# A change to a kernel

A Trainium2 kernel in raw Bass. Each change is traced through the code before it is run; then its result is given, and at the end why.

## The inputs

From the reference program:

~~~python
D_MODEL = 2048
BATCH = 1
SEQ = 256
DEPTH = 2
EXPAND = 2
W_MIX = EXPAND * D_MODEL
W_CONV = W_MIX // 2
CONV_GROUPS = 16
CONV_WIDTH = 3
N_RET_HEADS = 8
W_RET = W_MIX - W_CONV
RET_DV = W_RET // N_RET_HEADS
RET_DK = RET_DV // 2
W_QK = N_RET_HEADS * RET_DK
RET_CHUNK = 128
ROPE_THETA = 10000.0
NORM_EPS = 1e-6
W_IN_SPLITS = (W_CONV, W_CONV, W_CONV, W_CONV, W_QK, W_QK, W_RET, W_RET)
W_IN_TOTAL = sum(W_IN_SPLITS)
kernel_name = "hybrid_shortconv_retention_parallel_heads"
_drawn_inputs = setup_inputs
def setup_inputs(seed: int = 0) -> dict:
    key = jax.random.key(seed)
    ks = jax.random.split(key, 12)
    f32 = jnp.float32
    x = jax.random.normal(ks[0], (BATCH, SEQ, D_MODEL), f32)
    c = jax.random.normal(ks[1], (BATCH, D_MODEL), f32)
    offset = jax.random.randint(ks[2], (BATCH, 1), 0, 1024, dtype=jnp.int32)
    positions = jnp.arange(SEQ, dtype=jnp.int32)[None, :] + offset
    norm_pre = 1.0 + 0.05 * jax.random.normal(ks[3], (DEPTH, D_MODEL), f32)
    norm_post = 1.0 + 0.05 * jax.random.normal(ks[4], (DEPTH, D_MODEL), f32)
    w_ada = 0.1 * D_MODEL ** -0.5 * jax.random.normal(ks[5], (DEPTH, D_MODEL, 3 * D_MODEL), f32)
    b_ada = 0.01 * jax.random.normal(ks[6], (DEPTH, 3 * D_MODEL), f32)
    w_in = D_MODEL ** -0.5 * jax.random.normal(ks[7], (DEPTH, D_MODEL, W_IN_TOTAL), f32)
    conv_w = CONV_WIDTH ** -0.5 * jax.random.normal(ks[8], (DEPTH, CONV_WIDTH, W_CONV), f32)
    gn_gain = 1.0 + 0.05 * jax.random.normal(ks[9], (DEPTH, W_RET), f32)
    w_out = W_MIX ** -0.5 * jax.random.normal(ks[10], (DEPTH, W_MIX, D_MODEL), f32)
    return {"x": x, "c": c, "positions": positions, "norm_pre": norm_pre, "norm_post": norm_post,
            "w_ada": w_ada, "b_ada": b_ada, "w_in": w_in, "conv_w": conv_w,
            "gn_gain": gn_gain, "w_out": w_out}
def setup_inputs(seed=0):
    import zlib
    import numpy as np
    out = dict(_drawn_inputs(seed))
    spreads = {}
    factors = {'norm_pre': 6.423, 'norm_post': 8.0, 'b_ada': 3.971, 'gn_gain': 200.0}
    for name, (base, spread) in spreads.items():
        noise = np.random.default_rng([zlib.crc32(name.encode()), seed]).standard_normal(out[name].shape)
        drawn = base * np.exp(spread * noise) if base else spread * noise
        out[name] = __import__('jax').numpy.asarray(drawn.astype(out[name].dtype))
    for name, factor in factors.items():
        out[name] = (out[name] * factor).astype(out[name].dtype)
    return out
~~~

## The kernel

This version passes the check below. Parts that the changes do not touch are left out, as marked.

~~~python
import math
from contextlib import ExitStack
import numpy as np
import concourse.bass as bass
from concourse import mybir
F32 = mybir.dt.float32
F32R = mybir.dt.float32r
I32 = mybir.dt.int32
ALU = mybir.AluOpType
ACT = mybir.ActivationFunctionType
P = 128
D = 2048
S = 256
LAYERS = 2
KT = D // P
NT = S // P
W_CONV = 2048
HEADS = 8
DK, DV = 128, 256
W_QK = HEADS * DK
CONV_K = 3
EPS = 1e-6
COL_GB, COL_GC, COL_U, COL_G = 0, W_CONV, 2 * W_CONV, 3 * W_CONV
COL_Q = 4 * W_CONV
COL_V = COL_Q + 2 * W_QK
COL_GR = COL_V + HEADS * DV
BLK = 512
TILES = BLK // P
CK = 4
GROUPS = KT // CK
SLOTS = 4
QK, VV, GC, UU, GB, GG, GR = range(7)
BLOCKS = 7
TURNS = 4
CH_TURN = BLOCKS * GROUPS
CH_OUT = (2 * D // (CK * P)) * (D // BLK)
OUT_CH = 2 * D // (CK * P)
CH_LAYER = TURNS * CH_TURN + CH_OUT
POOL_G = 3
SQUARE_ORDER = (0, 1, 3, 2)
LEAD = 4
COL = 32
ADA_START = 8
ADA_TURN = (3, 1)
Z_TURN = 26
Z_OUT = D // P
Z_LAYER = TURNS * Z_TURN + Z_OUT
LO_TURN = 24
LO_LAYER = TURNS * LO_TURN + Z_OUT
PRM_B, PRM_PRE, PRM_POST, PRM_GN, PRM_C, PRM_CW = 0, 96, 128, 160, 192, 208
PRM = 304
def ada_before(layer):
    n = ADA_TURN[layer] * GROUPS
    at = [0] * (CH_TURN + LEAD)
    for i in range(n):
        at[LEAD + 1 + (i * (CH_TURN - LEAD)) // n] += 1
    return at
def mod_points(layer):
    return (GC, GB, GR) if layer == 0 else (GR,)
def build(nc, x, c, positions, norm_pre, norm_post, w_ada, b_ada, w_in, conv_w, gn_gain, w_out,
          consts, decay, out):
    ctx = ExitStack()
    with ctx:
        def sb(name, shape, dt=F32):
            return ctx.enter_context(nc.sbuf_tensor(name, shape, dt))
        def sem(name):
            return ctx.enter_context(nc.semaphore(name))
        xT = sb("xT", [P, KT, S])
        H = sb("H", [P, KT, 2 * S], F32R)
        Y2 = sb("Y2", [P, KT, 2 * S], F32R)
        yr = sb("yr", [P, KT, S])
        stage = sb("stage", [P, SLOTS, CK, BLK])
# ... lines 73 to 76 left out
        bufC = sb("bufC", [P, 4, S])
        cu = sb("cu", [P, 4, S + 2])
        v_sb = sb("v_sb", [P, NT, 2 * DV])
        sg = sb("sg", [P, 4, S])
        p_sb = sb("p_sb", [P, 2, 3 * P])
        lo_sb = sb("lo_sb", [P, 2, S])
        dec = sb("dec", [P, 2, S])
        cos_t = sb("cos_t", [P, S])
        sin_t = sb("sin_t", [P, S])
        acc = sb("acc", [P, BLK])
# ... lines 87 to 94 left out
        c_cols = sb("c_cols", [P, KT, COL])
# ... lines 96 to 105 left out
        Z = [ctx.enter_context(nc.psum_tensor(f"Z{t}", [P, 2 * S], F32)) for t in range(4)]
        SC = [ctx.enter_context(nc.psum_tensor(f"SC{t}", [P, 2 * S], F32)) for t in range(2)]
        IN = [ctx.enter_context(nc.psum_tensor(f"IN{t}", [P, 2 * S], F32)) for t in range(2)]
        s_par = sem("params_loaded")
        s_x = sem("x_loaded")
        s_pos = sem("positions_loaded")
        s_dec = sem("decay_loaded")
        s_stage = [sem(f"stage_loaded{i}") for i in range(SLOTS)]
        s_k = [sem(f"k_columns_loaded{i}") for i in range(GROUPS)]
        s_used = sem("stage_used")
# ... lines 116 to 119 left out
        s_z = sem("z_free")
        s_swap = sem("qk_swapped")
        s_rope = sem("rope_done")
        s_sgr = sem("silu_gr_done")
        s_sc = sem("scores_done")
        s_p = sem("p_done")
        s_in = sem("inner_done")
        s_mv = sem("head_stats_done")
        s_rs = sem("head_rstd_done")
        s_yn = sem("heads_normalised")
        s_tr = sem("heads_transposed")
        s_yr = sem("yret_done")
# ... lines 132 to 139 left out
        s_acc = sem("ada_acc_done")
# ... lines 141 to 156 left out
        s_adapart = sem("ada_chunk_multiplied")
# ... lines 158 to 176 left out
        s_held = {e: sem(f"{e}_held") for e in ("sp", "dve", "pool")}
        block = ctx.enter_context(nc.Block())
        def hold(eng, name):
            eng.sem_inc(s_held[name], 1)
        class Steps:
            def __init__(self, eng, s):
                self.eng, self.s, self.n, self.turn, self.per = eng, s, 0, None, 0
            def then(self, ins):
                ins.then_inc(self.s, 1)
                self.n += 1
                self.last = self.n if self.turn is None else self.n + self.turn * self.per
            def wait(self):
                self.eng.wait_ge(self.s, self.last)
            def loop(self, turn, per):
                self.turn, self.per, self.at = turn, per, self.n
            def end(self, turns):
                assert self.n - self.at == self.per, (self.n - self.at, self.per)
                self.n += self.per * (turns - 1)
                self.turn = None
        def stage_pos(layer, j, w):
            base = ADA_START * GROUPS
            for earlier in range(layer):
                base += TURNS * (CH_TURN + ADA_TURN[earlier] * GROUPS) + CH_OUT
            return base + w + sum(ada_before(layer)[:w + 1]) + j * (CH_TURN + ADA_TURN[layer] * GROUPS)
        def out_pos(layer, nb, w):
            return stage_pos(layer, TURNS, 0) + OUT_CH * nb + w
        def ck(layer, j, w):
            return CH_LAYER * layer + w + j * CH_TURN
        def ck_out(layer, nb, w):
            return CH_LAYER * layer + TURNS * CH_TURN + w + nb * OUT_CH
        def z_at(layer, j, b):
            return 4 + Z_LAYER * layer + 4 * b - (2 if b > VV else 0) + j * Z_TURN
        def zlo_at(layer, j, b):
            return LO_LAYER * layer + 4 * b - (4 if b > VV else 0) + j * LO_TURN
        def z_out(layer, nb):
            return 4 + Z_LAYER * layer + TURNS * Z_TURN + nb * 4
        def zlo_out(layer, nb):
            return LO_LAYER * layer + TURNS * LO_TURN + nb * 4
        def ada_no(layer, j, m):
            return ADA_START + (TURNS * ADA_TURN[0] if layer else 0) + m + j * ADA_TURN[layer]
        def ada_bank(b):
            return SC[1] if b == GC else IN[1]
        def out_banks(g):
            return (Z[0:2], Z[2:4], SC, Z[0:2])[g]
        ADA_WHAT = (((0, 2), (1, 1), (1, 0)), ((1, 2),))
        @block.sync
        def _(sp):
            def load(slot, pos, dst, src, first=False):
                if not first:
                    sp.wait_ge(s_used, pos - SLOTS + 1)
                    hold(sp, "sp")
                sp.dma_start(dst, src).then_inc(s_stage[slot], 16)
            def rows(w, kc):
                return w[kc * CK * P:(kc + 1) * CK * P, :].rearrange("(a p) n -> p a n", p=P)
            sp.dma_start(ident[:, :], consts).then_inc(s_par, 16)
            pr = yr[:, :, :].rearrange("p t s -> p (t s)")
            for l in range(LAYERS):
# ... lines 234 to 239 left out
                sp.dma_start(bufA[48 * l:48 * l + 48, 2, 0:P],
                             conv_w[l, :, :].rearrange("k (r q) -> (k r) q", q=P)).then_inc(s_par, 16)
            sp.dma_start(bufA[96:112, 1, 0:P], c[0, :].rearrange("(r q) -> r q", q=P)).then_inc(s_par, 16)
            pos = 0
            for g in range(GROUPS):
                for part in (1, 0):
                    for kc in range(GROUPS):
                        col = part * D + g * BLK
                        if pos >= SLOTS:
                            sp.wait_ge(s_adapart, pos - SLOTS + 1)
                        load(pos % SLOTS, pos, stage[:, pos % SLOTS, :, :],
                             rows(w_ada[0, :, :], kc)[:, :, col:col + BLK], first=True)
                        if pos == SLOTS - 1:
                            for i in range(NT):
                                sp.dma_start(pr[:, i * D:(i + 1) * D], x[0, i * P:(i + 1) * P, :]).then_inc(s_x, 16)
                        pos += 1
            sp.wait_ge(s_adapart, GROUPS * ADA_START)
            sp.dma_start(dec[:, :, :], decay[0, :, :, :]).then_inc(s_dec, 16)
            for l in range(LAYERS):
                before = ada_before(l)
                with sp.Fori(0, TURNS) as j:
                    slot0 = stage_pos(l, 0, 0) % SLOTS
                    assert slot0 == 0
                    ada = 0
                    for w in range(CH_TURN):
                        for i in range(before[w]):
                            al, part = ADA_WHAT[l][ada // GROUPS]
                            rel = stage_pos(l, 0, w) - before[w] + i
                            p = stage_pos(l, j, w) - before[w] + i
                            load(rel % SLOTS, p, stage[:, rel % SLOTS, :, :],
                                 rows(w_ada[al, :, :], ada % GROUPS)[:, :, bass.ds(j * BLK + part * D, BLK)])
                            ada += 1
                        rel, p = stage_pos(l, 0, w), stage_pos(l, j, w)
                        b, kc = divmod(w, GROUPS)
                        dst = stage[:, rel % SLOTS, :, :]
                        src = rows(w_in[l, :, :], kc)
                        if b == QK:
                            sp.wait_ge(s_used, p - SLOTS + 1)
                            hold(sp, "sp")
                            sp.dma_start(dst[:, :, 0:2 * DK], src[:, :, bass.ds(j * 2 * DK + COL_Q, 2 * DK)])\
                                .then_inc(s_stage[rel % SLOTS], 16)
                            sp.dma_start(dst[:, :, 2 * DK:], src[:, :, bass.ds(j * 2 * DK + COL_Q + W_QK, 2 * DK)])\
                                .then_inc(s_k[kc], 16)
                        else:
                            col = {VV: COL_V, GR: COL_GR, GC: COL_GC, UU: COL_U, GB: COL_GB, GG: COL_G}[b]
                            load(rel % SLOTS, p, dst, src[:, :, bass.ds(j * BLK + col, BLK)])
                        if w == CH_TURN - 4:
                            sp.wait_ge(s_p, 2 * TURNS * l + 2 + 2 * j)
                            hold(sp, "sp")
                            sp.dma_start(dec[:, :, :], decay[bass.ds(j + 1, 1), :, :, :]
                                         .rearrange("o p h s -> p (o h) s")).then_inc(s_dec, 16)
                for kc in range(GROUPS):
                    sp.sem_inc(s_k[kc], 16)
                with sp.Fori(0, D // BLK) as nb:
# ... lines 294 to 296 left out
            for g in range(GROUPS):
                for i in range(NT):
                    sp.wait_ge(s_oc[i], g + 1)
                    sp.dma_start(out[0, i * P:(i + 1) * P, g * BLK:(g + 1) * BLK],
                                 stage[:, i, g, :]).then_inc(s_out, 16)
            sp.wait_ge(s_out, 16 * GROUPS * NT)
        @block.scalar
        def _(act):
            def split(slot, value, w, n, block=GROUPS):
                parity = w % 2
                act.wait_ge(s_stage[slot], value)
                for h in range(2):
                    act.wait_ge(s_pe, 4 * n + (4 if h or w % block == 1 else 2))
                    nc.scalar.copy(w_hi[:, 2 * parity + h, :, :],
                                   stage[:, slot, 2 * h:2 * h + 2, :]).then_inc(s_hi, 1)
            def z_low(pe, t, zlo, z):
                act.wait_ge(s_pe, pe)
                act.wait_ge(s_z, z)
                nc.scalar.copy(lo_sb[:, t % 2, :], Z[t][:, S:2 * S]).then_inc(s_zlo, 1)
            def ada_hi(k):
                act.wait_ge(s_acc, k + 1)
                act.wait_ge(s_mm, k)
                nc.scalar.copy(acc_hi[:, :], acc[:, :]).then_inc(s_ahi, 1)
            def x_squares(base, k):
                for i, g in enumerate(SQUARE_ORDER):
                    if k and g == POOL_G:
                        act.wait_ge(s_xp, k)
                    else:
                        act.wait_ge(s_xn, base + g + 1)
                    if i >= 2:
                        act.wait_ge(s_xsum, KT * k + 4 * (i - 1))
                    nc.scalar.activation((bufA, bufB)[i % 2][:, :, :], xT[:, 4 * g:4 * g + 4, :],
                                         ACT.Square).then_inc(s_xsq, 1)
            def h_hi(l, g):
                for t in range(4):
                    k = 4 * g + t
                    act.wait_ge(s_hf, KT * l + k + 1)
                    nc.scalar.activation(H[:, k, 0:S], (bufA, bufB)[g % 2][:, t, :], ACT.Identity,
                                         bias=mod[:, 48 * l + k:48 * l + k + 1]).then_inc(s_hhi, 1)
            act.dma_start(bufC[:, 0, :].bitcast(I32),
                          positions.rearrange("a s -> (a s)").partition_broadcast(P)).then_inc(s_pos, 16)
            act.wait_ge(s_tpc, 4)
            nc.scalar.activation(c_cols[:, :, 0], prm[:, PRM_C:PRM_C + KT], ACT.Silu).then_inc(s_cs, 1)
            nc.scalar.activation(c_silu[:, :], prm[:, PRM_C:PRM_C + KT], ACT.Silu).then_inc(s_cs, 1)
            for g in range(GROUPS):
                for i in range(2):
                    act.wait_ge(s_tp, 3 + 2 * g + i + 1)
                    nc.scalar.copy(xT[:, 4 * g + 2 * i:4 * g + 2 * i + 2, :],
                                   (SC, IN)[g % 2][i][:, :].rearrange("p (t s) -> p t s", t=2)).then_inc(s_xc, 1)
            act.wait_ge(s_xc, 2 * GROUPS)
            act.sem_inc(s_xn, GROUPS)
            def first_split(l, w):
                p = stage_pos(l, 0, w)
                act.wait_ge(s_k[w], 16 * ((TURNS + 1) * l + 1))
                split(p % SLOTS, 16 * (p // SLOTS + 1), w, ck(l, 0, w))
            x_squares(0, 0)
# ... lines 353 to 355 left out
            act.wait_ge(s_tab, 1)
            nc.scalar.activation(sin_t[:, :], bufC[:, 1, :], ACT.Sin).then_inc(s_sin, 1)
            nc.scalar.activation(cos_t[:, :], bufC[:, 1, :], ACT.Sin, scale=0.5).then_inc(s_sin, 1)
            for g in range(1, GROUPS):
                ada_hi(2 * g)
                ada_hi(2 * g + 1)
                if g == GROUPS - 1:
                    first_split(0, 0)
                h_hi(0, g)
            for l in range(LAYERS):
                before = ada_before(l)
                span = CH_TURN + ADA_TURN[l] * GROUPS
                if l:
                    for g in range(GROUPS):
                        h_hi(l, g)
                for w in range(1 if l == 0 else 2, LEAD):
                    first_split(l, w)
                with act.Fori(0, TURNS) as j:
                    seen = 0
                    for w in range(LEAD, CH_TURN + LEAD):
                        rel = stage_pos(l, 0, w)
                        if w >= CH_TURN:
                            act.wait_ge(s_k[w - CH_TURN], j * 16 + 16 * ((TURNS + 1) * l + 2))
                        split(rel % SLOTS, j * (16 * span // SLOTS) + 16 * (rel // SLOTS + 1), w, ck(l, j, w))
                        seen += before[w]
# ... lines 381 to 383 left out
                        if (b, w % GROUPS) == (GC, 3):
                            act.wait_ge(s_rs, TURNS * l + 1 + j)
                            for q in range(4):
                                ins = nc.scalar.activation(bufC[:, q, :], IN[q // 2][:, (q % 2) * DV:(q % 2 + 1) * DV],
                                                           ACT.Identity, bias=nb4[:, q:q + 1], scale=rs4[:, q:q + 1])
                            ins.then_inc(s_yn, 1)
                        if (b, w % GROUPS) == (GG, 3):
                            act.wait_ge(s_y, TURNS * l + 1 + j)
                            nc.scalar.copy(Y2[:, bass.ds(j * 4, 4), 0:S], bufC[:, :, :]).then_inc(s_yhi, 1)
                        if w % GROUPS:
                            continue
# ... lines 395 to 457 left out
        def _(dve):
            me = Steps(dve, s_vd)
            V = nc.vector
            def split(slot, parity, n, rest=None):
                for h in range(2):
                    dve.wait_ge(s_hi, 2 * n + h + 1)
                    ins = V.tensor_tensor(w_lo[:, 2 * parity + h, :, :], stage[:, slot, 2 * h:2 * h + 2, :],
                                          w_hi[:, 2 * parity + h, :, :].bitcast(F32), ALU.subtract)
                    ins.then_inc(s_lo, 1)
                if rest:
                    rest()
                dve.wait_ge(s_lo, 2 * n + 2)
                used(2 if rest else 1)
# ... lines 471 to 484 left out
            def ada_low(k):
                dve.wait_ge(s_ahi, k + 1)
                V.tensor_tensor(acc_lo[:, :], acc[:, :], acc_hi[:, :].bitcast(F32), ALU.subtract).then_inc(s_alo, 1)
            def used(count=1):
                dve.sem_inc(s_used, count)
            def mods(k, col, bank):
                dve.wait_ge(s_mm, k + 1)
                V.tensor_tensor(mod[:, bass.ds(col, 4)], ada_bank(bank)[:, 0:8:2], prm[:, bass.ds(col, 4)], ALU.add)\
                    .then_inc(s_mod, 1)
            def z_out_of(t, zlo, dst):
                dve.wait_ge(s_zlo, zlo)
                V.tensor_tensor(dst, Z[t][:, 0:S], lo_sb[:, t % 2, :], ALU.add).then_inc(s_z, 1)
            def rstd(k, bank):
                by_token = diag.rearrange("p (i q) -> p i q", i=NT)
                every = ident[:, 0:P].rearrange("p (o q) -> p o q", o=1).broadcast_to([P, NT, P])
                me.then(V.tensor_tensor(by_token, bank[:, 0:S].rearrange("p (i q) -> p i q", i=NT), every, ALU.mult))
                me.wait()
                me.then(V.tensor_reduce(var2[:, :], by_token, mybir.AxisListType.X, ALU.add))
                me.wait()
                me.then(V.tensor_scalar(var2[:, :], var2[:, :], 1.0 / D, EPS, ALU.mult, ALU.add))
                me.wait()
                dve.sem_inc(s_var, 1)
                dve.wait_ge(s_pow, k)
                for i in range(NT):
                    ins = V.tensor_scalar(diag[:, i * P:(i + 1) * P], ident[:, 0:P], rs2[:, i:i + 1], None, ALU.mult)
                ins.then_inc(s_diag, 1)
                dve.wait_ge(s_rt, k)
            def spread(bank):
                return bank[:, S:2 * S].rearrange("p (o s) -> p o s", o=1).broadcast_to([P, 4, S])
            def h_scale(l, g):
                gains = ga[:, 4 * g:4 * g + 4]
                me.then(V.scalar_tensor_tensor(gains, mod[:, 48 * l + KT + 4 * g:48 * l + KT + 4 * g + 4],
                                               1.0, prm[:, PRM_PRE + KT * l + 4 * g:PRM_PRE + KT * l + 4 * g + 4],
                                               ALU.add, ALU.mult))
                me.wait()
                for t in range(4):
                    k = 4 * g + t
                    V.scalar_tensor_tensor((bufA, bufB)[g % 2][:, t, :], xT[:, k, :], ga[:, k:k + 1], SC[0][:, S:2 * S],
                                           ALU.mult, ALU.mult).then_inc(s_hf, 1)
            def h_low(l, g):
                for t in range(4):
                    k = 4 * g + t
                    dve.wait_ge(s_hhi, KT * l + k + 1)
                    V.scalar_tensor_tensor(H[:, k, S:2 * S], (bufA, bufB)[g % 2][:, t, :], mod[:, 48 * l + k:48 * l + k + 1],
                                           H[:, k, 0:S].bitcast(F32), ALU.add, ALU.subtract).then_inc(s_h, 1)
# ... lines 530 to 546 left out
            for k in range(ADA_START):
                g, part = k // 2, 1 - k % 2
                dve.wait_ge(s_adapart, GROUPS * (k + 1))
                V.tensor_copy(acc[:, :], Z[2 + k % 2][:, :]).then_inc(s_acc, 1)
                ada_low(k)
                mods(k, KT * part + 4 * g, 1)
                if k == 1:
                    dve.wait_ge(s_xsum, KT)
                    rstd(1, SC[0])
                if k == ADA_START - 1:
                    split(stage_pos(0, 0, 0) % SLOTS, 0, ck(0, 0, 0))
                if part == 0:
                    dve.wait_ge(s_mod, k + 1)
                    h_scale(0, g)
                    h_low(0, g)
            for l in range(LAYERS):
                yhi0 = l * (TURNS + GROUPS)
                before = ada_before(l)
                span = CH_TURN + ADA_TURN[l] * GROUPS
                for w in range(1 if l == 0 else 2, LEAD):
                    split(stage_pos(l, 0, w) % SLOTS, w % 2, ck(l, 0, w))
                with dve.Fori(0, TURNS) as j:
                    me.loop(j, PER_TURN[l])
                    seen = 0
# ... lines 571 to 647 left out
                def out_block(nb, first=False, last=False):
                    for w in range(LEAD if first else 1, OUT_CH + (0 if last and l == LAYERS - 1 else 1)):
                        split(w % SLOTS, w % 2, ck_out(l, nb, w))
                        if first and w < LEAD + GROUPS:
                            q = 4 * (w - LEAD)
                            dve.wait_ge(s_yhi, yhi0 + TURNS + w - LEAD + 1)
                            V.tensor_tensor(H[:, q:q + 4, S:2 * S], yr[:, q:q + 4, :],
                                            H[:, q:q + 4, 0:S].bitcast(F32), ALU.subtract).then_inc(s_hr, 1)
                    for t in range(TILES):
                        z_out_of(t, zlo_out(l, nb) + t + 1,
                                 yr[:, bass.ds(nb * 4 + t, 1), :].rearrange("p o s -> p (o s)"))
# ... lines 659 to 687 left out
        def _(pool):
            me = Steps(pool, s_pd)
            G = nc.gpsimd
            def step(ins):
                me.then(ins)
                me.wait()
            def rstd(k):
                pool.wait_ge(s_var, k)
                G.tensor_tensor(rs2[:, :], var2[:, :], mhalf[:, 0:NT], ALU.pow).then_inc(s_pow, 1)
# ... lines 697 to 723 left out
            def all4(t):
                return t[:, :].rearrange("p (o s) -> p o s", o=1).broadcast_to([P, 4, S])
# ... lines 726 to 766 left out
        def _(pe):
            T = nc.tensor
            I = ident[:, 0:P]
            def order(tiles, last):
                if last:
                    return [(t, a) for t in range(tiles) for a in range(CK)]
                return [(t, 2 * h + a) for h in range(2) for t in range(tiles) for a in range(2)]
            def chunk(parity, n, kc, rhs, z, nk=GROUPS, h=None):
                for t, a in order(TILES, kc == nk - 1):
                    if kc == 0 and a == 0:
                        pe.wait_ge(s_z, z(t))
                    if t == 0 and a % 2 == 0:
                        pe.wait_ge(s_lo, 2 * n + a // 2 + 1)
                        if h is not None:
                            pe.wait_ge(s_h, h + CK * kc + a + 2)
                    wh = w_hi[:, 2 * parity + a // 2, a % 2, t * P:(t + 1) * P]
                    wl = w_lo[:, 2 * parity + a // 2, a % 2, t * P:(t + 1) * P]
                    act = rhs(CK * kc + a)
                    start = kc == 0 and a == 0
                    stop = kc == nk - 1 and a == CK - 1
                    if start:
                        T.matmul(Z[t][:, :], wh, act, start=True, stop=False)
                    ins = T.matmul(Z[t][:, 0:S], wl, act[:, 0:S], start=False, stop=False)
                    if not start:
                        ins = T.matmul(Z[t][:, :], wh, act, start=False, stop=stop)
                    if kc == nk - 1 and a == CK - 1:
                        ins.then_inc(s_pe, 1)
                    elif kc < nk - 1 and a % 2 and t == TILES - 1:
                        ins.then_inc(s_pe, 2)
            def v_chunk(parity, n, kc, z):
                for i, a in order(NT, kc == GROUPS - 1):
                    if kc == 0 and a == 0:
                        pe.wait_ge(s_z, z(i))
                    if i == 0 and a % 2 == 0:
                        pe.wait_ge(s_lo, 2 * n + a // 2 + 1)
                    wh = w_hi[:, 2 * parity + a // 2, a % 2, :]
                    wl = w_lo[:, 2 * parity + a // 2, a % 2, :]
                    hh = H[:, CK * kc + a, i * P:(i + 1) * P]
                    hl = H[:, CK * kc + a, S + i * P:S + (i + 1) * P]
                    T.matmul(Z[i][:, :], hh, wh, start=kc == 0 and a == 0, stop=False)
                    T.matmul(Z[i][:, :], hh, wl, start=False, stop=False)
                    ins = T.matmul(Z[i][:, :], hl, wh, start=False,
                                   stop=kc == GROUPS - 1 and a == CK - 1)
                    if kc == GROUPS - 1 and a == CK - 1:
                        ins.then_inc(s_pe, 2)
                    elif kc < GROUPS - 1 and a % 2 and i == NT - 1:
                        ins.then_inc(s_pe, 2)
            def ada_sum(k, b):
                pe.wait_ge(s_alo, k + 1)
                for t in range(TILES):
                    T.matmul(ada_bank(b)[:, 2 * t:2 * t + 2], acc_hi[:, t * P:(t + 1) * P], ones_r[:, :], start=True, stop=False)
                    ins = T.matmul(ada_bank(b)[:, 2 * t:2 * t + 2], acc_lo[:, t * P:(t + 1) * P], ones_r[:, :], start=False, stop=True)
                ins.then_inc(s_mm, 1)
            def spread(k, banks):
                pe.wait_ge(s_diag, k)
                for bank, done in zip(banks, (s_rt, s_rt2)):
                    T.matmul(bank[:, S:2 * S], ones[:, :], diag, start=True, stop=True).then_inc(done, 1)
            def keep_clock(n):
                for _ in range(n):
                    T.matmul(Z[0][:, 0:P], ones[:, :], ones[:, :], start=True, stop=True)
            def x_sum(k):
                for g in range(GROUPS):
                    pe.wait_ge(s_xsq, GROUPS * k + g + 1)
                    for t in range(4):
                        T.matmul(SC[0][:, 0:S], ones[:, :], (bufA, bufB)[g % 2][:, t, :], start=g == 0 and t == 0,
                                 stop=g == 3 and t == 3).then_inc(s_xsum, 1)
# ... lines 833 to 835 left out
            def x_transposes():
                pe.wait_ge(s_x, 32)
                rows = yr[:, :, :].rearrange("p t s -> p (t s)")
                for g in range(GROUPS):
# ... lines 840 to 845 left out
                                ins = T.transpose((SC, IN)[g % 2][i][:, q * S + tok * P:q * S + (tok + 1) * P],
                                                  rows[:, col:col + P], I)
                        ins.then_inc(s_tp, 1)
            pe.sem_inc(s_pe, 8)
            pe.wait_ge(s_tpc, 5)
            pe.wait_ge(s_cs, 2)
            for k in range(ADA_START):
                if k >= 2:
                    pe.wait_ge(s_acc, k - 1)
                for kc in range(GROUPS):
                    pe.wait_ge(s_stage[kc], 16 * (k + 1))
                    for a in range(CK):
                        ins = T.matmul(Z[2 + k % 2][COL * a:COL * (a + 1), :], c_cols[:, CK * kc + a, :], stage[:, kc, a, :],
                                       start=kc == 0, stop=kc == GROUPS - 1)
                    ins.then_inc(s_adapart, 1)
                    if (k, kc) == (3, 0):
                        spread(1, SC[:1])
# ... lines 863 to 867 left out
                    if k > 1:
                        pe.wait_ge(s_mod, k - 1)
                    ada_sum(k - 1, GR)
            pe.wait_ge(s_mod, ADA_START - 1)
            ada_sum(ADA_START - 1, GR)
            for l in range(LAYERS):
                with nc.Fori(0, TURNS, engines=(mybir.EngineType.PE,), hint_back_edge=True) as j:
                    for b in range(BLOCKS):
                        pb = b - 1 if b else GR
                        z0 = z_at(l, j, b) - (2 if pb == VV else 4)
                        for kc in range(GROUPS):
                            w = GROUPS * b + kc
                            z = lambda t: z0 + min(t + 1, 2 if pb == VV else 4)
                            if b == VV:
                                v_chunk(w % 2, ck(l, j, w), kc, z)
                            else:
                                chunk(w % 2, ck(l, j, w), kc, lambda k: H[:, k, :], z, h=KT * l if b == QK else None)
                        if b == VV:
                            pe.wait_ge(s_rope, TURNS * l + 1 + j)
                            pe.wait_ge(s_yr, 4 * TURNS * l + 4 + 4 * j)
                            for h in range(2):
                                q, k = bufC[:, h, :], bufC[:, 2 + h, :]
                                T.matmul(SC[h][:, 0:S], k[:, 0:P], q, start=True, stop=True)
                                T.matmul(SC[h][:, S:S + P], k[:, P:S], q[:, P:S], start=True, stop=True).then_inc(s_sc, 1)
                        if b == GC:
                            for h in range(2):
                                pe.wait_ge(s_p, 2 * TURNS * l + h + 1 + 2 * j)
                                pe.wait_ge(s_z, z_at(l, j, GC))
                                v0, v1 = (v_sb[:, i, h * DV:(h + 1) * DV] for i in range(NT))
                                T.matmul(IN[h][:, 0:DV], p_sb[:, h, 0:P], v0, start=True, stop=True)
                                T.matmul(IN[h][:, DV:2 * DV], p_sb[:, h, P:2 * P], v0, start=True, stop=False)
                                T.matmul(IN[h][:, DV:2 * DV], p_sb[:, h, 2 * P:3 * P], v1, start=False, stop=True)\
                                    .then_inc(s_in, 1)
                        if b == UU:
                            pe.wait_ge(s_yn, TURNS * l + 1 + j)
                            for h in range(2):
                                for e in range(2):
                                    for i in range(NT):
                                        ins = T.transpose(SC[h][:, e * S + i * P:e * S + (i + 1) * P],
                                                          bufC[:, 2 * h + i, e * P:(e + 1) * P], I)
                                ins.then_inc(s_tr, 1)
                        if b in mod_points(l):
                            ada_sum(ada_no(l, j, mod_points(l).index(b)), b)
                def src(k):
                    return Y2[:, k, :] if k < KT else H[:, k - KT, :]
                for nb in range(D // BLK):
                    if nb == 1:
                        pe.wait_ge(s_mod, ada_no(l, TURNS, 0))
                    for w in range(OUT_CH):
                        if nb == 0:
# ... lines 918 to 921 left out
                        chunk(w % 2, ck_out(l, nb, w), w, src, lambda t: z_out(l, nb) - 4 + t + 1, nk=OUT_CH)
                pe.wait_ge(s_opre, (D // BLK - 1) * (l + 1))
                for t in range(2):
                    T.matmul(IN[0][:, 0:S], ones[:, :], bufB[:, t, :], start=t == 0, stop=False)
# ... lines 926 to 949 left out
PER_TURN = [ADA_TURN[l] * GROUPS * CK + 4 + (CONV_K - 1) * TILES for l in range(LAYERS)]
FRONT = 3
CONV_STEPS = ((UU, 2), (GB, 0), (GB, 2))
# ... lines 953 to 961 left out
    dec = np.where(diff[None] >= 0, gamma[:, None, None] ** np.maximum(diff, 0)[None], 0.0) * DK ** -0.5
    dec = dec.reshape(TURNS, 2, P, S).transpose(0, 2, 1, 3)
    dec = np.concatenate([dec, dec[:1]])
    return cst, np.ascontiguousarray(dec.astype(np.float32))
_INS = ["x", "c", "positions", "norm_pre", "norm_post", "w_ada", "b_ada", "w_in", "conv_w", "gn_gain", "w_out"]
def kernel(**inputs):
# ... lines 968 to 971 left out
    for name in _INS:
        a = np.ascontiguousarray(inputs[name])
        arrays[f"in_{name}"] = a
        args.append(nc.dram_tensor(f"in_{name}", a.shape, mybir.dt.from_np(a.dtype), kind="ExternalInput").ap())
    for name, a in zip(("consts", "decay"), constants()):
        arrays[name] = a
        args.append(nc.dram_tensor(name, a.shape, F32, kind="ExternalInput").ap())
    args.append(nc.dram_tensor("out", (1, S, D), F32, kind="ExternalOutput").ap())
# ... lines 980 to 983 left out
~~~

## The check

Each version is built for the chip and then run in the instruction-level simulator with its race detector on. The run must end, and the outputs must be finite and agree with the reference within bounds. A version can fail by a data race, a semaphore race, a deadlock, NaN or inf, wrong values, a read of memory that it has not written, or a refusal by the build. The simulator fills memory that was never written with NaN and refuses most reads of bytes that still belong to an earlier tile. The race detector takes semaphore waits and drains, with what follows from them, as order. Queue order serves between TensorE's matmuls and transposes, except in the row-tile case below; on another engine it does not order a compute instruction's write after an earlier compute instruction's read, whatever the distance. It also counts as data races, when nothing orders them, two engines on one PSUM bank and 32-partition quadrant, reads included; two matmuls from different row tiles of one tiling mode into one bank and quadrant; and two Pool instructions in which different Q7 cores both read or both write the same 16 partitions, the cores being counted from each operand's start partition. A wait on an engine's compute instruction covers its earlier compute instructions. Most reads of SBUF or PSUM bytes last written under another tensor's name are refused, padding included.

## Change 1, to the kernel above

~~~diff
--- before.py
+++ after.py
@@ -198,6 +198,8 @@
             for earlier in range(layer):
                 base += TURNS * (CH_TURN + ADA_TURN[earlier] * GROUPS) + CH_OUT
             return base + w + sum(ada_before(layer)[:w + 1]) + j * (CH_TURN + ADA_TURN[layer] * GROUPS)
+        def start_pos(w):
+            return GROUPS * (ADA_START - LEAD + 1) + w * (GROUPS + 1)
         def out_pos(layer, nb, w):
             return stage_pos(layer, TURNS, 0) + OUT_CH * nb + w
         def ck(layer, j, w):
@@ -214,6 +216,8 @@
             return LO_LAYER * layer + TURNS * LO_TURN + nb * 4
         def ada_no(layer, j, m):
             return ADA_START + (TURNS * ADA_TURN[0] if layer else 0) + m + j * ADA_TURN[layer]
+        def row_bank(k):
+            return Z[2 + k] if k < 2 else (IN[0], SC[1])[k % 2]
         def ada_bank(b):
             return SC[1] if b == GC else IN[1]
         def out_banks(g):
@@ -240,54 +244,67 @@
                 sp.dma_start(bufA[48 * l:48 * l + 48, 2, 0:P],
                              conv_w[l, :, :].rearrange("k (r q) -> (k r) q", q=P)).then_inc(s_par, 16)
             sp.dma_start(bufA[96:112, 1, 0:P], c[0, :].rearrange("(r q) -> r q", q=P)).then_inc(s_par, 16)
+            def load_qk(l, j, kc, slot):
+                dst, src = stage[:, slot, :, :], rows(w_in[l, :, :], kc)
+                sp.dma_start(dst[:, :, 0:2 * DK], src[:, :, bass.ds(j * 2 * DK + COL_Q, 2 * DK)])\
+                    .then_inc(s_stage[slot], 16)
+                sp.dma_start(dst[:, :, 2 * DK:], src[:, :, bass.ds(j * 2 * DK + COL_Q + W_QK, 2 * DK)])\
+                    .then_inc(s_k[kc], 16)
             pos = 0
-            for g in range(GROUPS):
-                for part in (1, 0):
-                    for kc in range(GROUPS):
+            for k in range(ADA_START):
+                g, part = k // 2, 1 - k % 2
+                for kc in range(GROUPS + (1 if k >= ADA_START - LEAD else 0)):
+                    first_w = k - (ADA_START - LEAD)
+                    if pos >= SLOTS:
+                        if pos - SLOTS in [start_pos(w) for w in range(LEAD)]:
+                            sp.wait_ge(s_used, GROUPS * ADA_START + first_w)
+                        else:
+                            old = pos - SLOTS - sum(start_pos(w) < pos - SLOTS for w in range(LEAD))
+                            sp.wait_ge(s_adapart, old + 1)
+                    if kc == GROUPS:
+                        assert pos == start_pos(first_w)
+                        load_qk(0, 0, first_w, pos % SLOTS)
+                    else:
                         col = part * D + g * BLK
-                        if pos >= SLOTS:
-                            sp.wait_ge(s_adapart, pos - SLOTS + 1)
                         load(pos % SLOTS, pos, stage[:, pos % SLOTS, :, :],
                              rows(w_ada[0, :, :], kc)[:, :, col:col + BLK], first=True)
-                        if pos == SLOTS - 1:
-                            for i in range(NT):
-                                sp.dma_start(pr[:, i * D:(i + 1) * D], x[0, i * P:(i + 1) * P, :]).then_inc(s_x, 16)
-                        pos += 1
+                    if pos == SLOTS - 1:
+                        for i in range(NT):
+                            sp.dma_start(pr[:, i * D:(i + 1) * D], x[0, i * P:(i + 1) * P, :]).then_inc(s_x, 16)
+                    pos += 1
             sp.wait_ge(s_adapart, GROUPS * ADA_START)
             sp.dma_start(dec[:, :, :], decay[0, :, :, :]).then_inc(s_dec, 16)
+            def turn(l, j, first=0):
+                before = ada_before(l)
+                ada = 0
+                for w in range(first, CH_TURN):
+                    for i in range(before[w]):
+                        al, part = ADA_WHAT[l][ada // GROUPS]
+                        rel = stage_pos(l, 0, w) - before[w] + i
+                        p = stage_pos(l, j, w) - before[w] + i
+                        load(rel % SLOTS, p, stage[:, rel % SLOTS, :, :],
+                             rows(w_ada[al, :, :], ada % GROUPS)[:, :, bass.ds(j * BLK + part * D, BLK)])
+                        ada += 1
+                    slot, p = stage_pos(l, 0, w) % SLOTS, stage_pos(l, j, w)
+                    b, kc = divmod(w, GROUPS)
+                    if b == QK:
+                        sp.wait_ge(s_used, p - SLOTS + 1)
+                        hold(sp, "sp")
+                        load_qk(l, j, kc, slot)
+                    else:
+                        col = {VV: COL_V, GR: COL_GR, GC: COL_GC, UU: COL_U, GB: COL_GB, GG: COL_G}[b]
+                        load(slot, p, stage[:, slot, :, :],
+                             rows(w_in[l, :, :], kc)[:, :, bass.ds(j * BLK + col, BLK)])
+                    if w == CH_TURN - 4:
+                        sp.wait_ge(s_p, 2 * TURNS * l + 2 + 2 * j)
+                        hold(sp, "sp")
+                        sp.dma_start(dec[:, :, :], decay[bass.ds(j + 1, 1), :, :, :]
+                                     .rearrange("o p h s -> p (o h) s")).then_inc(s_dec, 16)
             for l in range(LAYERS):
-                before = ada_before(l)
-                with sp.Fori(0, TURNS) as j:
-                    slot0 = stage_pos(l, 0, 0) % SLOTS
-                    assert slot0 == 0
-                    ada = 0
-                    for w in range(CH_TURN):
-                        for i in range(before[w]):
-                            al, part = ADA_WHAT[l][ada // GROUPS]
-                            rel = stage_pos(l, 0, w) - before[w] + i
-                            p = stage_pos(l, j, w) - before[w] + i
-                            load(rel % SLOTS, p, stage[:, rel % SLOTS, :, :],
-                                 rows(w_ada[al, :, :], ada % GROUPS)[:, :, bass.ds(j * BLK + part * D, BLK)])
-                            ada += 1
-                        rel, p = stage_pos(l, 0, w), stage_pos(l, j, w)
-                        b, kc = divmod(w, GROUPS)
-                        dst = stage[:, rel % SLOTS, :, :]
-                        src = rows(w_in[l, :, :], kc)
-                        if b == QK:
-                            sp.wait_ge(s_used, p - SLOTS + 1)
-                            hold(sp, "sp")
-                            sp.dma_start(dst[:, :, 0:2 * DK], src[:, :, bass.ds(j * 2 * DK + COL_Q, 2 * DK)])\
-                                .then_inc(s_stage[rel % SLOTS], 16)
-                            sp.dma_start(dst[:, :, 2 * DK:], src[:, :, bass.ds(j * 2 * DK + COL_Q + W_QK, 2 * DK)])\
-                                .then_inc(s_k[kc], 16)
-                        else:
-                            col = {VV: COL_V, GR: COL_GR, GC: COL_GC, UU: COL_U, GB: COL_GB, GG: COL_G}[b]
-                            load(rel % SLOTS, p, dst, src[:, :, bass.ds(j * BLK + col, BLK)])
-                        if w == CH_TURN - 4:
-                            sp.wait_ge(s_p, 2 * TURNS * l + 2 + 2 * j)
-                            hold(sp, "sp")
-                            sp.dma_start(dec[:, :, :], decay[bass.ds(j + 1, 1), :, :, :]
-                                         .rearrange("o p h s -> p (o h) s")).then_inc(s_dec, 16)
+                if l == 0:
+                    turn(0, 0, first=LEAD)
+                with sp.Fori(1 if l == 0 else 0, TURNS) as j:
+                    turn(l, j)
                 for kc in range(GROUPS):
                     sp.sem_inc(s_k[kc], 16)
                 with sp.Fori(0, D // BLK) as nb:
@@ -346,7 +363,7 @@
             act.wait_ge(s_xc, 2 * GROUPS)
             act.sem_inc(s_xn, GROUPS)
             def first_split(l, w):
-                p = stage_pos(l, 0, w)
+                p = stage_pos(l, 0, w) if l else start_pos(w)
                 act.wait_ge(s_k[w], 16 * ((TURNS + 1) * l + 1))
                 split(p % SLOTS, 16 * (p // SLOTS + 1), w, ck(l, 0, w))
             x_squares(0, 0)
@@ -356,19 +373,19 @@
             act.wait_ge(s_tab, 1)
             nc.scalar.activation(sin_t[:, :], bufC[:, 1, :], ACT.Sin).then_inc(s_sin, 1)
             nc.scalar.activation(cos_t[:, :], bufC[:, 1, :], ACT.Sin, scale=0.5).then_inc(s_sin, 1)
-            for g in range(1, GROUPS):
-                ada_hi(2 * g)
-                ada_hi(2 * g + 1)
-                if g == GROUPS - 1:
-                    first_split(0, 0)
-                h_hi(0, g)
+            for k in range(2, ADA_START):
+                ada_hi(k)
+                if ADA_START - LEAD <= k < ADA_START - 1:
+                    first_split(0, k - (ADA_START - LEAD))
+                if k % 2:
+                    h_hi(0, k // 2)
             for l in range(LAYERS):
                 before = ada_before(l)
                 span = CH_TURN + ADA_TURN[l] * GROUPS
                 if l:
                     for g in range(GROUPS):
                         h_hi(l, g)
-                for w in range(1 if l == 0 else 2, LEAD):
+                for w in range(LEAD - 1 if l == 0 else 2, LEAD):
                     first_split(l, w)
                 with act.Fori(0, TURNS) as j:
                     seen = 0
@@ -547,14 +564,15 @@
             for k in range(ADA_START):
                 g, part = k // 2, 1 - k % 2
                 dve.wait_ge(s_adapart, GROUPS * (k + 1))
-                V.tensor_copy(acc[:, :], Z[2 + k % 2][:, :]).then_inc(s_acc, 1)
+                V.tensor_copy(acc[:, :], row_bank(k)[:, :]).then_inc(s_acc, 1)
                 ada_low(k)
+                if ADA_START - LEAD <= k < ADA_START - 1:
+                    w = k - (ADA_START - LEAD)
+                    split(start_pos(w) % SLOTS, w % 2, ck(0, 0, w))
                 mods(k, KT * part + 4 * g, 1)
                 if k == 1:
                     dve.wait_ge(s_xsum, KT)
                     rstd(1, SC[0])
-                if k == ADA_START - 1:
-                    split(stage_pos(0, 0, 0) % SLOTS, 0, ck(0, 0, 0))
                 if part == 0:
                     dve.wait_ge(s_mod, k + 1)
                     h_scale(0, g)
@@ -563,8 +581,8 @@
                 yhi0 = l * (TURNS + GROUPS)
                 before = ada_before(l)
                 span = CH_TURN + ADA_TURN[l] * GROUPS
-                for w in range(1 if l == 0 else 2, LEAD):
-                    split(stage_pos(l, 0, w) % SLOTS, w % 2, ck(l, 0, w))
+                for w in range(LEAD - 1 if l == 0 else 2, LEAD):
+                    split((stage_pos(l, 0, w) if l else start_pos(w)) % SLOTS, w % 2, ck(l, 0, w))
                 with dve.Fori(0, TURNS) as j:
                     me.loop(j, PER_TURN[l])
                     seen = 0
@@ -846,6 +864,43 @@
                                 ins = T.transpose((SC, IN)[g % 2][i][:, q * S + tok * P:q * S + (tok + 1) * P],
                                                   rows[:, col:col + P], I)
                         ins.then_inc(s_tp, 1)
+            def turn(l, j, first=0):
+                for b in range(BLOCKS):
+                    pb = b - 1 if b else GR
+                    z0 = z_at(l, j, b) - (2 if pb == VV else 4)
+                    for kc in range(first if b == QK else 0, GROUPS):
+                        w = GROUPS * b + kc
+                        z = lambda t: z0 + min(t + 1, 2 if pb == VV else 4)
+                        if b == VV:
+                            v_chunk(w % 2, ck(l, j, w), kc, z)
+                        else:
+                            chunk(w % 2, ck(l, j, w), kc, lambda k: H[:, k, :], z, h=KT * l if b == QK else None)
+                    if b == VV:
+                        pe.wait_ge(s_rope, TURNS * l + 1 + j)
+                        pe.wait_ge(s_yr, 4 * TURNS * l + 4 + 4 * j)
+                        for h in range(2):
+                            q, k = bufC[:, h, :], bufC[:, 2 + h, :]
+                            T.matmul(SC[h][:, 0:S], k[:, 0:P], q, start=True, stop=True)
+                            T.matmul(SC[h][:, S:S + P], k[:, P:S], q[:, P:S], start=True, stop=True).then_inc(s_sc, 1)
+                    if b == GC:
+                        for h in range(2):
+                            pe.wait_ge(s_p, 2 * TURNS * l + h + 1 + 2 * j)
+                            pe.wait_ge(s_z, z_at(l, j, GC))
+                            v0, v1 = (v_sb[:, i, h * DV:(h + 1) * DV] for i in range(NT))
+                            T.matmul(IN[h][:, 0:DV], p_sb[:, h, 0:P], v0, start=True, stop=True)
+                            T.matmul(IN[h][:, DV:2 * DV], p_sb[:, h, P:2 * P], v0, start=True, stop=False)
+                            T.matmul(IN[h][:, DV:2 * DV], p_sb[:, h, 2 * P:3 * P], v1, start=False, stop=True)\
+                                .then_inc(s_in, 1)
+                    if b == UU:
+                        pe.wait_ge(s_yn, TURNS * l + 1 + j)
+                        for h in range(2):
+                            for e in range(2):
+                                for i in range(NT):
+                                    ins = T.transpose(SC[h][:, e * S + i * P:e * S + (i + 1) * P],
+                                                      bufC[:, 2 * h + i, e * P:(e + 1) * P], I)
+                            ins.then_inc(s_tr, 1)
+                    if b in mod_points(l):
+                        ada_sum(ada_no(l, j, mod_points(l).index(b)), b)
             pe.sem_inc(s_pe, 8)
             pe.wait_ge(s_tpc, 5)
             pe.wait_ge(s_cs, 2)
@@ -855,7 +910,7 @@
                 for kc in range(GROUPS):
                     pe.wait_ge(s_stage[kc], 16 * (k + 1))
                     for a in range(CK):
-                        ins = T.matmul(Z[2 + k % 2][COL * a:COL * (a + 1), :], c_cols[:, CK * kc + a, :], stage[:, kc, a, :],
+                        ins = T.matmul(row_bank(k)[COL * a:COL * (a + 1), :], c_cols[:, CK * kc + a, :], stage[:, kc, a, :],
                                        start=kc == 0, stop=kc == GROUPS - 1)
                     ins.then_inc(s_adapart, 1)
                     if (k, kc) == (3, 0):
@@ -868,46 +923,16 @@
                     if k > 1:
                         pe.wait_ge(s_mod, k - 1)
                     ada_sum(k - 1, GR)
+                if ADA_START - LEAD <= k < ADA_START - 1:
+                    w = k - (ADA_START - LEAD)
+                    chunk(w % 2, ck(0, 0, w), w, lambda k: H[:, k, :], lambda t: t + 1, h=0)
             pe.wait_ge(s_mod, ADA_START - 1)
             ada_sum(ADA_START - 1, GR)
             for l in range(LAYERS):
-                with nc.Fori(0, TURNS, engines=(mybir.EngineType.PE,), hint_back_edge=True) as j:
-                    for b in range(BLOCKS):
-                        pb = b - 1 if b else GR
-                        z0 = z_at(l, j, b) - (2 if pb == VV else 4)
-                        for kc in range(GROUPS):
-                            w = GROUPS * b + kc
-                            z = lambda t: z0 + min(t + 1, 2 if pb == VV else 4)
-                            if b == VV:
-                                v_chunk(w % 2, ck(l, j, w), kc, z)
-                            else:
-                                chunk(w % 2, ck(l, j, w), kc, lambda k: H[:, k, :], z, h=KT * l if b == QK else None)
-                        if b == VV:
-                            pe.wait_ge(s_rope, TURNS * l + 1 + j)
-                            pe.wait_ge(s_yr, 4 * TURNS * l + 4 + 4 * j)
-                            for h in range(2):
-                                q, k = bufC[:, h, :], bufC[:, 2 + h, :]
-                                T.matmul(SC[h][:, 0:S], k[:, 0:P], q, start=True, stop=True)
-                                T.matmul(SC[h][:, S:S + P], k[:, P:S], q[:, P:S], start=True, stop=True).then_inc(s_sc, 1)
-                        if b == GC:
-                            for h in range(2):
-                                pe.wait_ge(s_p, 2 * TURNS * l + h + 1 + 2 * j)
-                                pe.wait_ge(s_z, z_at(l, j, GC))
-                                v0, v1 = (v_sb[:, i, h * DV:(h + 1) * DV] for i in range(NT))
-                                T.matmul(IN[h][:, 0:DV], p_sb[:, h, 0:P], v0, start=True, stop=True)
-                                T.matmul(IN[h][:, DV:2 * DV], p_sb[:, h, P:2 * P], v0, start=True, stop=False)
-                                T.matmul(IN[h][:, DV:2 * DV], p_sb[:, h, 2 * P:3 * P], v1, start=False, stop=True)\
-                                    .then_inc(s_in, 1)
-                        if b == UU:
-                            pe.wait_ge(s_yn, TURNS * l + 1 + j)
-                            for h in range(2):
-                                for e in range(2):
-                                    for i in range(NT):
-                                        ins = T.transpose(SC[h][:, e * S + i * P:e * S + (i + 1) * P],
-                                                          bufC[:, 2 * h + i, e * P:(e + 1) * P], I)
-                                ins.then_inc(s_tr, 1)
-                        if b in mod_points(l):
-                            ada_sum(ada_no(l, j, mod_points(l).index(b)), b)
+                if l == 0:
+                    turn(0, 0, first=LEAD - 1)
+                with nc.Fori(1 if l == 0 else 0, TURNS, engines=(mybir.EngineType.PE,), hint_back_edge=True) as j:
+                    turn(l, j)
                 def src(k):
                     return Y2[:, k, :] if k < KT else H[:, k - KT, :]
                 for nb in range(D // BLK):
~~~

### Trace

1. Hunks in order.
 - `start_pos(w)` is new: 4·(8−4+1)+5w = 20, 25, 30, 35.
 - `row_bank(k)` is new: Z[2], Z[3] for k = 0, 1, then IN[0] and SC[1] alternately.
 - sync prologue: the first four w_in chunks are interleaved into the w_ada loads, with new waits on `s_used` and `s_adapart`. `load_qk` and `turn` are factored out, layer 0 turn 0 is peeled from w = 4, and the Fori starts at 1.
 - scalar: `first_split` uses `start_pos`, and chunks 0..2 are split after `ada_hi(4..6)`.
 - vector: `acc` is copied from `row_bank(k)`, chunks 0..2 are split at k = 4..6, and chunk 3 before the loop.
 - tensor: `turn` is factored out; the start matmuls write `row_bank(k)`; `chunk` runs for w = 0..2 after k = 4..6; turn 0 is peeled from kc = 3.

2. sync positions, by hand. k = 0..3 take pos 0..15, slots 0..3 in order. k = 4 takes pos 16..19 in slots 0..3, then pos 20 = start_pos(0) in slot 0. k = 5 takes pos 21, 22, 23, 24 in slots 1, 2, 3, 0, then pos 25 in slot 1. k = 6 takes 26..29 in slots 2, 3, 0, 1, then 30 in slot 2. k = 7 takes 31..34 in slots 3, 0, 1, 2, then 35 in slot 3. The next is stage_pos(0,0,4) = 32+4+0 = 36, slot 0, since `ada_before` puts its first entry at index 5. The count joins up with the loop.

3. Waits of those loads. Pos 20 has pos−4 = 16, old = 16, so `s_adapart` ≥ 17, which is k = 4, kc = 0. Pos 21 needs 18, pos 22 needs 19, pos 23 needs 20. Pos 24 has pos−4 = 20, a start position, so it waits `s_used` ≥ 32+1 = 33. Pos 25 has pos−4 = 21, old = 20, so `s_adapart` ≥ 21. These formulas suppose that the tensor engine reads k = 5, kc = 0 from slot 1 (pos 21), as loaded.

4. Does the tensor engine read that slot? Its start loop keeps `pe.wait_ge(s_stage[kc], 16 * (k + 1))` and the moving operand `stage[:, kc, a, :]`. Only the output bank changed. For k ≤ 4, slot = kc and both agree: k = 4, kc = 3 waits `s_stage[3]` ≥ 80, pos 3, 7, 11, 15, 19. For k = 5, kc = 0 it waits `s_stage[0]` ≥ 96. Increments on slot 0 are pos 0, 4, 8, 12, 16 (80) and pos 20 through `load_qk` (96). So the wait is met by the w_in chunk, and the matmuls read q/k weights out of slot 0, while the w_ada chunk for kc = 0 lies in slot 1.

5. What orders this read against the next write of slot 0, pos 24? Pos 24 waits only `s_used` ≥ 33. `load(..., first=True)` adds no wait. The value 33 comes from `used()` in the vector engine's `split(start_pos(0) % SLOTS, 0, ck(0,0,0))`, after its subtracts. The start of `s_used` is in left-out lines, but it must stand at 32 for the stage_pos arithmetic of the loop (pos 36 waits 33 there), and in any case no tensor engine read is named in that wait.
 The tensor engine reaches k = 5 after `chunk(0, 0, 0, ...)`, which waits `s_lo` ≥ 1 and 2 from the same split. So after the split two things proceed independently: the DMA of pos 24 writes `stage[:, 0]`, and the tensor engine runs the chunk and then reads `stage[:, 0]` at k = 5, kc = 0. Nothing makes either wait for the other. This is a read and a write of the same SBUF bytes without order.

6. The same shift, next slot. At k = 5, kc = 1 the tensor engine waits `s_stage[1]` ≥ 96 and reads slot 1 (pos 21). Pos 25, which overwrites slot 1, needs only `s_adapart` ≥ 21, posted by k = 5, kc = 0, before the kc = 1 read. A second race follows. Moreover, no wait places the completion of pos 21 before pos 25 is issued; the Trainium skill's DMA page says that two DMAs sharing one semaphore can fill each other's counts, so the wait of 96 on `s_stage[1]` could be met by mixed increments as well. That is a semaphore race, but pos 25 comes after the k = 5, kc = 0 matmuls already in conflict with pos 24.

7. Does a deadlock come before? k = 5, kc = 2, 3 wait for pos 22, 23, which need `s_adapart` 19, 20: met. k = 6 waits 112 on each slot: pos 24 (`s_used` 33), 25 (21), 26 (old = 21, 22), 27 (23): met. k = 7 waits 128: pos 28 (24), 29 (`s_used` 34, after split 1), 30 (25), 31 (26): met. No cycle in the printed lines.

8. Would values be right if the race were ignored? For k = 5, `c_cols[:, 0..3, :]` multiplies q/k weights in slot 0, and kc = 1 multiplies the rows of kc = 0. The scale or shift columns in `mod` come out wrong. So wrong values stand behind the race.

9. Scalar and vector splits. `first_split(0, 0)` waits `s_k[0]` ≥ 16 and `s_stage[0]` ≥ 16·(20//4+1) = 96, which is pos 20. `s_pe` for n = 0 needs 2 or 4, and `pe.sem_inc(s_pe, 8)` covers n = 0 and 1 (w = 1 needs 8). w = 2 needs 10, and chunk 0 posts 4 to reach 12. `ada_hi(4)` waits `s_mm` ≥ 4, posted by `ada_sum(3)` inside k = 4. These progress.

10. H for the early chunks. `chunk(..., h=0)` for w waits `s_h` up to 4w+4. `h_low(0, g)` runs at k = 2g+1, so w = 0, 1, 2 at k = 4, 5, 6 need groups done at k = 1, 3, 5. The vector engine issues them earlier, and `h_hi` runs at odd k on scalar. That holds.

11. Banks. Z[2] and Z[3] are now written by chunk 0 from k = 4 on; their last start reads are k = 0, 1, and the tensor engine has waited `s_acc` ≥ 3 by then. IN[0] and SC[1] at k ≥ 2 follow the transposes, whose placing is partly left out; `ada_sum(..., GR)` uses IN[1], a different bank. For k = 4 into IN[0], `s_acc` ≥ 3 covers the copy of k = 2.

12. Weighing. The tensor engine's start loop still indexes the slot by kc and the count by k+1, whereas the interleaved loads shift the slots by one for each inserted chunk from k = 5. The first consequence is the unordered pair of pos 24's DMA write and the k = 5, kc = 0 read of `stage[:, 0]`, present on every schedule. Mixed increments on `s_stage[1]` and wrong modulation values come later. The forecast is a data race on `stage`.

Verdict before the run: it fails with a data race (chance of passing: 3 in 100).

### Result

The version failed with a data race.

~~~text
RaceCondition: Single-core race (core 0)
READ(stage) without proper synchronization with prior op WRITE(stage) that updates stage_loaded0 to 112, but this READ only waited on stage_loaded0 >= 96. The prior op is SDMA packets on HWDGE queue of SP (qSPDynamicHW) engines 0,1,2,3,4,5,6,7,8,9,10,11,12,13,14,15 (#39 on engine 0).
Prior Instruction I-112 :  SP DMACopy wait:S[stage_used]>=33 out=[dt.float32@stage_set:[[8192, 128], [512, 4], [1, 512]]] in=[dt.float32@in_w_ada_set+9438208:[[6144, 128], [786432, 4], [1, 512]]] queue=qSPDynamicHW mode=Copy oob_is_err=True cce_op=AluOpType.bypass single_packet=False ant_dge_precooked=True  update:S[stage_loaded0]+=16
Current Instruction I-6345 :  PE Matmult wait:S[stage_loaded0]>=96 out=[dt.float32@SC1_set:[[512, 32], [1, 512]]] in=[dt.float32@stage_set:[[8192, 128], [1, 512]], dt.float32@c_cols_set:[[512, 128], [1, 32]]] start_tensor_calc=True stop_tensor_calc=False tile_size=(128, 32) tile_position=(0, 0) 
~~~

## Trying a fix

Steps 4 and 5 found it. I-6345 is the k = 5, kc = 0 matmul into `SC1`, waiting `stage_loaded0` ≥ 96; I-112 is pos 24, raising it to 112. The start loop must take slot and count from the load's position.

~~~diff
--- before.py
+++ after.py
@@ -909,7 +909,8 @@
                     pe.wait_ge(s_acc, k - 1)
                 for kc in range(GROUPS):
-                    pe.wait_ge(s_stage[kc], 16 * (k + 1))
+                    at = GROUPS * k + kc + max(0, k - (ADA_START - LEAD))
+                    pe.wait_ge(s_stage[at % SLOTS], 16 * (at // SLOTS + 1))
                     for a in range(CK):
-                        ins = T.matmul(row_bank(k)[COL * a:COL * (a + 1), :], c_cols[:, CK * kc + a, :], stage[:, kc, a, :],
+                        ins = T.matmul(row_bank(k)[COL * a:COL * (a + 1), :], c_cols[:, CK * kc + a, :], stage[:, at % SLOTS, a, :],
                                        start=kc == 0, stop=kc == GROUPS - 1)
                     ins.then_inc(s_adapart, 1)
~~~

The position becomes 21..24, 26..29 and 31..34 for k = 5, 6, 7, matching the sync loads. Each overwrite then waits for the `s_adapart` or `s_used` count that its slot's last reader posts, and pos 36 joins the loop in slot 0. No wait cycle appears. The remaining risk is left-out code: a `keep_clock` call after k = 4 would overwrite the open sum in `Z[0]`. Since the run reached k = 5, the earlier bank changes seem sound. Chance of passing: 88 in 100.

The patched version passed the check.

The run confirms that the start loop now reads each w_ada chunk at its own slot and count, and it shows no fault behind the first; the patched version was not run on a chip. The patch cures the fault and gives up nothing of the change: no wait is added, and two existing lines are re-indexed. The pass bears out that no left-out `keep_clock` call spoils `Z[0]`, a risk that the forecast guessed at.

## Why change 1 failed

The message shows a read that nothing orders against the next write of the same bytes. The rule is that a read must come after the write whose data it wants, and the next write of those bytes must come after the read. Awaiting 112 on slot 0 would not have mended it, since position 24 holds another chunk. Before the change each k filled the ring of four slots exactly once, so slot `kc` and count `16 * (k + 1)` were those of its own chunk, and the next load of the slot waited for the `s_adapart` that this read posts.

A chip would be harmed: by the code, TensorE multiplies q/k weights in place of w_ada rows even if the DMA comes late (not run).

The trace in hindsight. The forecast was right. Steps 4 and 5 decided it. Step 5's start value of 32 for `s_used` rests on left-out lines, as it says; the message confirms only the wait of 33.

Step 6's second conflict, position 25 over the kc = 1 read of slot 1, and its mixed increments were not reported by a run. The patched version has neither: k = 5, kc = 0 waits there for 96 on slot 1, position 21, before it posts the `s_adapart` of 21 that position 25 needs. Step 8's wrong values were likewise never reported, and their source is gone. The pass settles for the checker the doubts of steps 7 and 9 to 11.

To carry over. When a load stream gains entries in a shared ring, recompute for every reader the slot and the semaphore count from the new position. Then check that the next write of that slot waits for that reader.
